# A change to a kernel

A Trainium2 kernel in raw Bass. Each change is traced through the code before it is run; then its result is given, and at the end why.

## The inputs

From the reference program:

~~~python
D_MODEL = 1024
BATCH = 1
SEQ = 256
DEPTH = 1
HEAD_DIM = 64
MIX_WIDTH = D_MODEL
ATTN_HEADS = 6
ATTN_KV_HEADS = 2
ATTN_GROUP = ATTN_HEADS // ATTN_KV_HEADS
ATTN_WIDTH = ATTN_HEADS * HEAD_DIM
ATTN_KV_WIDTH = ATTN_KV_HEADS * HEAD_DIM
WINDOW = 128
BLOCK_Q = 128
N_BUCKETS = 32
MAX_EXACT = N_BUCKETS // 2
MAX_DISTANCE = WINDOW
RWKV_HEADS = 6
RWKV_HEAD_DIM = 64
RWKV_WIDTH = RWKV_HEADS * RWKV_HEAD_DIM
D_DECAY_LORA = 32
D_AAA_LORA = 32
D_MV_LORA = 16
D_GATE_LORA = 64
RWKV_SHIFT_COLS = 3 * RWKV_WIDTH + D_DECAY_LORA + D_AAA_LORA + D_GATE_LORA
MEM_TOKENS = 256
MEM_HEADS = 4
MEM_WIDTH = MIX_WIDTH - ATTN_WIDTH - RWKV_WIDTH
IN_BASE = ATTN_WIDTH + 2 * ATTN_KV_WIDTH + RWKV_SHIFT_COLS + MEM_WIDTH
D_FF = 2816
CONV_WIDTH = 3
EPS = 1e-6
GN_EPS = 64e-5
L2_EPS = 1e-12
MOBA_HEADS = 8
MOBA_HEAD_DIM = 64
MOBA_BLOCK = 256
MOBA_TOPK = 3
MOBA_Q_CHUNK = 64
DIFF_HEADS = 4
DIFF_HEAD_DIM = 64
ATTN_Q_BLOCK = 128
ROPE_THETA = 10000.0
N_GROUPS = 4
EXPERT_TOPK = 2
def setup_inputs(seed=0):
    out = dict(first_inputs(seed))
    for name, value in second_inputs(seed + 1).items():
        if name != "x":
            out[name + "_2"] = value
    return out
def setup_inputs(seed=0):
    import zlib
    import numpy as np
    out = dict(_drawn_inputs(seed))
    spreads = {}
    factors = {'attn_q_norm': 3.748,
     'attn_k_norm': 3.945,
     'attn_sinks': 8.0,
     'rwkv_w2': 2.744,
     'rwkv_k_k': 3.917,
     'rwkv_ln_b': 7.286,
     'mem_norm_g': 5.857,
     'mem_q_norm': 8.0,
     'mem_k_norm': 8.0,
     'conv_b': 3.394,
     'b_ada_2': 3.362,
     'norm1_g_2': 8.0,
     'lambda_q1_2': 8.0,
     'lambda_k1_2': 8.0,
     'lambda_q2_2': 3.106,
     'lambda_k2_2': 7.409,
     'diff_subln_g_2': 8.0,
     'norm2_g_2': 7.447,
     'b_group_2': 8.0,
     'b_expert_2': 22.271,
     'final_g_2': 8.266}
    for name, (base, spread) in spreads.items():
        noise = np.random.default_rng([zlib.crc32(name.encode()), seed]).standard_normal(out[name].shape)
        drawn = base * np.exp(spread * noise) if base else spread * noise
        out[name] = jnp.asarray(drawn.astype(out[name].dtype))
    for name, factor in factors.items():
        out[name] = (out[name] * factor).astype(out[name].dtype)
    return out
~~~

## The kernel

This version passes the check below. Parts that the changes do not touch are left out, as marked.

~~~python
import math
import numpy as np
import concourse.bass as bass
from concourse import mybir
T = 256
D = 1024
NEG = -1.0e30
LAM0 = 0.8 - 0.6 * math.exp(-0.3 * 0)
NSLOT = 32
NE = 32
def const_layout():
    names = [("ident", 128), ("ones", 128), ("perm", 128), ("cos", 256), ("sin", 256),
             ("caus", 128), ("SU", 128), ("IU", 128),
             ("iota", 32), ("key4", 4), ("key32", 32), ("hs", 30), ("hs2", 30), ("OHB", 1024),
# ... lines 15 to 20 left out
def const_table():
# ... lines 22 to 49 left out
    put("iota", np.arange(32)[None, :])
    put("key4", 8 - np.arange(4)[None, :])
    put("key32", 64 - np.arange(32)[None, :])
    hs = np.zeros((128, 30), np.float32)
    hs[:64, 14] = 1
    hs[64:, 15] = 1
    put("hs", hs)
    h2 = np.zeros((128, 30), np.float32)
    h2[:, 14:16] = 1
    put("hs2", h2)
    m = np.arange(384)
    dist = 255 - m
    ok = (dist >= 0) & (dist < 128)
    d = np.maximum(dist, 1).astype(np.float32)
    large = 16 + (np.log(d / np.float32(16)) / np.float32(math.log(8)) * np.float32(16)).astype(np.int32)
    bucket = np.where(dist < 16, np.maximum(dist, 0), np.minimum(large, 31))
    ob = np.zeros((128, 1024), np.float32)
    ob[64:96, 0:384] = (np.arange(32)[:, None] == bucket[None, :]) & ok[None, :]
    ob[0:16] = np.arange(16)[:, None] == np.arange(1024)[None, :] // 64
    put("OHB", ob)
    put("MR", np.where(ok, 0.0, NEG)[None, :].repeat(6, 0), 6)
    return c
PARAMS = [("mix_norm_g", 8), ("mem_norm_g", 8), ("ffn_norm_g", 8), ("norm1_g_2", 8), ("norm2_g_2", 8), ("c_2", 8),
          ("rwkv_mu", 10), ("rwkv_w0", 3), ("rwkv_a0", 3), ("rwkv_k_k", 3), ("rwkv_k_a", 3), ("rwkv_r_k", 3),
          ("rwkv_ln_w", 3), ("rwkv_ln_b", 3), ("diff_subln_g_2", 1),
          ("attn_q_norm", 1), ("attn_k_norm", 1), ("mem_q_norm", 1), ("mem_k_norm", 1),
          ("", 44), ("b_ada_2", 48), ("conv_b", 44), ("conv_w", 132)]
END = object()
SEMS = ["par", "par2", "x", "mem", "cst", "cst2", "bias", "gb", "rt", "fg", "out", "done", "go0", "go1", "go2",
        *[f"ring{i}" for i in range(7)],
        "zero", "pc", "par_v", "nsc", "nve", "npe", "nhi", "nlo", "ht1", "ft2", "fs_v", "fs_a",
        "rp", "rp_sb", "shift", "qp", "qk_sb", "bias_mm", "bias_v", "band", "lam", "lam_e",
        "hs_mm", "hs_v", "hs_r", "qk_sq", "qn_mm", "qn", "kb", "cp", "ada_mm", "ada_sb", "ada_sum", "ada", "md",
        *[f"u{i}_{n}" for i in range(2) for n in ("sc", "v", "e", "tr", "pt", "o", "c")],
        *["t_" + n for n in ("sc", "mx", "e", "n", "tr", "pt", "o", "c", "l")],
        "r_z", "r_mm", "r_lt", "r_lo", "r_kk", "r_kp", "r_L", "r_E", "r_AR", "r_bs", "r_T",
# ... lines 86 to 92 stand in the diff
class Count:
    def __init__(self):
        self.n = 0
    def up(self):
        self.n += 1
        return 1
class Queue:
    def __init__(self, eng):
        self.eng, self.seen = eng, {}
    def wait_ge(self, sem, value):
        if self.seen.get(id(sem), 0) < value:
            self.eng.wait_ge(sem, value)
            self.seen[id(sem)] = value
def block_kernel(nc, A, out):
    from contextlib import ExitStack
    F = mybir.dt.float32
    R = mybir.dt.float32r
    I32 = mybir.dt.int32
    ALU = mybir.AluOpType
    ACT = mybir.ActivationFunctionType
    AX = mybir.AxisListType
    MUL, ADD, SUB, MAX, EQ = ALU.mult, ALU.add, ALU.subtract, ALU.max, ALU.is_equal
    CL, CW = const_layout()
    CA = CL["bo"][0]
    BASE = 16512
    ctx = ExitStack()
    with ctx:
        s = {n: ctx.enter_context(nc.semaphore("s_" + n)) for n in SEMS}
        def sb(name, off, n, dt=F):
            if off + n > 53208:
                raise ValueError(name)
            return nc.alloc_sbuf_tensor_at(name, [128, n], dt, offset=BASE + 4 * off)[:, :]
        def v(ap, n):
            return ap.rearrange("p (n t) -> p n t", n=n)
        def bc(ap, shape):
            return ap.to_broadcast(shape)
        psum_all = ctx.enter_context(nc.psum_tensor("ps", [128, 4096], F))[:, :]
        psum = [psum_all[:, 512 * i:512 * i + 512] for i in range(8)]
        scratch = nc.dram_tensor("bias_scratch", [6, 384], F, kind="Internal")
# ... lines 132 to 210 left out
        OD = sb("od", 51872, 1024)
        mgr = [sb(f"mgr{z}", P1 + 2048 * z, 2048, R) for z in range(2)]
        mg = sb("mg", 36000, 2048)
        sq3 = sb("sq3", 38048, 1024)
        rs3 = sb("rs3", 39072, 512)
# ... lines 216 to 242 left out
        g8, cntf, cnti = sml(108, 1), sml(109, 1), sml(110, 1)
# ... lines 244 to 249 left out
        def col(name, i=0, n=1):
            return par[:, gpos[name] + i:gpos[name] + i + n]
# ... lines 252 to 328 left out
        def half_w(j):
            k = halves[j][1].shape[1]
            n = halves[j][1].shape[2]
            return [sp_r[j % 3][z][:, 0:k * n].rearrange("p (k n) -> p k n", k=k) for z in range(2)]
# ... lines 333 to 344 left out
        free = {b: [] for b in range(8)}
        kv, ka, kp_ = Count(), Count(), Count()
        def take(q, b):
            for w in free[b]:
                q.wait_ge(*w)
            return psum[b]
# ... lines 351 to 356 left out
        def par_pe(q, i, n, b):
            take(q, b)
            q.eng.transpose(psum[b][:, 0:n], rows[0:n, 128 * i:128 * i + 128], ident[0:n, 0:n]).then_inc(s["pc"], 1)
            free[b] = [(s["par_v"], i + 1)]
# ... lines 361 to 363 left out
        def norm_sc(q, n, src, rdy, junk):
            e = q.eng
            for h in range(2):
                for w in rdy[h]:
# ... lines 368 to 372 left out
        def norm_ve(q, n, src, dst, after=()):
# ... lines 374 to 384 left out
        def feat_pe(q, n, src, freed, cols=lambda a, k: a[:, 128 * k:128 * k + 128]):
            for h in range(2):
                q.wait_ge(s["nve"], 6 * n + 3 * h + 3)
                for k in range(0, 8, 4):
                    b = 4 * (n % 2) + 2 * h + k // 4
                    take(q, b)
# ... lines 391 to 393 left out
                    free[b] = [freed(2 * h + k // 4)]
        def feat_ve(q, n, dst, gcol, sem, parts=None):
            e = q.eng
            for h in range(2):
                for k in range(0, 8, 4):
# ... lines 399 to 401 left out
                    e.tensor_tensor(o, v(psum[4 * (n % 2) + i], 4), bc(gcol[:, k:k + 4].unsqueeze(2), [128, 4, 128]), MUL).then_inc(s[sem], 1)
                    if parts is not None:
                        hi, lo = (v(p, 8)[:, k:k + 4, 128 * h:128 * h + 128] for p in parts)
                        q.wait_ge(s["nhi"], 4 * (n - 2) + i + 1)
                        e.tensor_tensor(lo, o, hi.bitcast(F), SUB).then_inc(s["nlo"], 1)
        def hi_sc(q, n, src, parts, sem, per):
            for h in range(2):
                for k in range(0, 8, 4):
                    i = 2 * h + k // 4
                    sl = (slice(None), slice(k, k + 4), slice(128 * h, 128 * h + 128))
                    q.wait_ge(s[sem], per * (i + 1))
                    q.eng.activation(v(parts[0], 8)[sl], v(src, 8)[sl], ACT.Copy).then_inc(s["nhi"], 1)
# ... lines 414 to 418 left out
        def rproj_pe(q):
            q.wait_ge(s["ht1"], 4)
            for i in range(5):
                take(q, i)
# ... lines 423 to 428 left out
                free[i] = [(s["rp_sb"], i + 1)]
        def rproj_sc(q):
            for i in range(5):
                q.wait_ge(s["rp"], i + 1)
                q.eng.activation(v(pz, 10)[:, 2 * i:2 * i + 2, 1:257], v(psum[i], 2), ACT.Copy).then_inc(s["rp_sb"], 1)
        shv, pzv = v(sh, 10), v(pz, 10)
        def shift_ve(q):
# ... lines 436 to 438 left out
            e.tensor_tensor(shv, pzv[:, :, 0:256], pzv[:, :, 1:257], SUB).then_inc(s["shift"], 1)
            q.wait_ge(s["shift"], 1)
            q.wait_ge(s["par_v"], 1)
            e.tensor_tensor(shv, shv, bc(col("rwkv_mu", 0, 10).unsqueeze(2), [128, 10, 256]), MUL).then_inc(s["shift"], 1)
# ... lines 443 to 445 left out
        def qkproj_pe(q):
            q.wait_ge(s["ht1"], 8)
            for i in range(4):
                take(q, i)
# ... lines 450 to 455 left out
                free[i] = [(s["qk_sb"], i + 1)]
# ... lines 457 to 459 left out
            take(q, 4)
# ... lines 461 to 464 left out
            free[4] = [(s["qk_sb"], 5)]
            w = v(chunks["kv", 0].ap, 8)
            take(q, 5)
# ... lines 468 to 471 left out
            free[5] = [(s["qk_sb"], 6)]
        qkv = v(qk, 8)
        def qkproj_sc(q):
            for i in range(4):
                q.wait_ge(s["qp"], i + 1)
                q.eng.activation(qkv[:, 2 * i:2 * i + 2, :], v(psum[i], 2), ACT.Copy).then_inc(s["qk_sb"], 1)
            q.wait_ge(s["qp"], 5)
            q.eng.activation(va, psum[4][:, 0:256], ACT.Copy).then_inc(s["qk_sb"], 1)
            q.wait_ge(s["qp"], 6)
            q.eng.activation(vm, psum[5], ACT.Copy).then_inc(s["qk_sb"], 1)
        def bias_pe(q):
            q.wait_ge(s["par2"], N_PAR2)
            take(q, 7)
            mm(q, psum[7][0:6, 0:384], relb[64:96, 0:6], C["OHB"][64:96, 0:384]).then_inc(s["bias_mm"], 1)
            free[7] = [(s["bias_v"], 1)]
# ... lines 487 to 496 left out
        def band_pe(q):
            q.wait_ge(s["bias"], 32)
            for i, b in enumerate((4, 5, 7)):
                take(q, b)
                mm(q, psum[b], C["rev"], swr[:, 512 * i:512 * i + 512]).then_inc(s["bias_mm"], 1)
                free[b] = [(s["band"], i + 1)]
        def band_sc(q):
            for i, b in enumerate((4, 5, 7)):
                q.wait_ge(s["bias_mm"], 2 + i)
                q.eng.activation(swb[:, 512 * i:512 * i + 512], psum[b], ACT.Copy).then_inc(s["band"], 1)
        def lam_ve(q):
# ... lines 508 to 514 left out
            e.tensor_tensor(lam[:, 4:5], lam[:, 3:4], lam[:, 2:3], SUB).then_inc(s["lam"], 1)
            q.wait_ge(s["lam"], 3)
            e.tensor_scalar(lam[:, 4:5], lam[:, 4:5], -LAM0, None, ADD).then_inc(s["lam"], 1)
# ... lines 518 to 520 left out
        def hsum_pe(q, n, b, tiles, sel, rdy):
            q.wait_ge(*rdy)
            take(q, b)
            for i, a in enumerate(tiles):
                t = mm(q, psum[b][0:16, 0:256], C[sel][:, 14 - 2 * i:30 - 2 * i], a, i == 0, i == len(tiles) - 1)
            t.then_inc(s["hs_mm"], 1)
            free[b] = [(s["hs_v"], 2 * n + 1)]
        def hsum_ve(q, n, b, dst, scale, eps, floor=None):
            e = q.eng
            q.wait_ge(s["hs_mm"], n + 1)
            if floor is None:
                e.tensor_scalar(dst[0:16, 0:256], psum[b][0:16, 0:256], scale, eps, MUL, ADD).then_inc(s["hs_v"], 1)
            else:
                e.tensor_scalar(dst[0:16, 0:256], psum[b][0:16, 0:256], floor, None, MAX).then_inc(s["hs_v"], 1)
            q.wait_ge(s["hs_v"], 2 * n + 1)
            e.reciprocal(dst[0:16, 256:512], dst[0:16, 0:256]).then_inc(s["hs_v"], 1)
        def hsum_sc(q, n, dst):
            q.wait_ge(s["hs_v"], 2 * n + 2)
            q.eng.activation(dst[0:16, 0:256], dst[0:16, 256:512], ACT.Sqrt).then_inc(s["hs_r"], 1)
        def spread(q, o, i, src):
            return mm(q, o, C["OHB"][0:16, 128 * i:128 * i + 128], src[0:16, 0:256])
        GAINS = ["mem_q_norm", "mem_q_norm", "attn_q_norm", "attn_q_norm", "attn_q_norm", "attn_k_norm", "mem_k_norm", "mem_k_norm"]
        def qknorm_pe(q):
            hsum_pe(q, 0, 6, [v(sq1, 8)[:, i, :] for i in range(8)], "hs", (s["qk_sq"], 1))
            q.wait_ge(s["hs_r"], 1)
            for i in range(4):
                take(q, i)
                spread(q, psum[i][:, 0:256], 2 * i, rs1)
                spread(q, psum[i][:, 256:512], 2 * i + 1, rs1).then_inc(s["qn_mm"], 1)
                free[i] = [(s["qn"], 2 * i + 2)]
        def qknorm_ve(q):
# ... lines 552 to 555 left out
            hsum_ve(q, 0, 6, rs1, 1.0 / 64, 1e-6)
            for i in range(4):
                q.wait_ge(s["qn_mm"], i + 1)
                for h in range(2):
                    e.scalar_tensor_tensor(out=qkv[:, 2 * i + h, :], in0=qkv[:, 2 * i + h, :], scalar=col(GAINS[2 * i + h]),
                                           in1=psum[i][:, 256 * h:256 * h + 256], op0=MUL, op1=MUL).then_inc(s["qn"], 1)
        def kb_sc(q):
            q.wait_ge(s["qn"], 6)
            q.eng.activation(kb[0:64, :], qkv[64:128, 5, :], ACT.Copy).then_inc(s["kb"], 1)
            q.eng.activation(kb[64:128, :], qkv[0:64, 5, :], ACT.Copy).then_inc(s["kb"], 1)
# ... lines 566 to 569 left out
        def cpad_sc(q):
            q.wait_ge(s["cp"], 1)
            q.eng.activation(cpv[:, :, 0:1].rearrange("p k o -> p (k o)"), col("c_2", 0, 8), ACT.Silu).then_inc(s["cp"], 1)
        def ada_pe(q):
            for i in range(12):
# ... lines 575 to 578 left out
                take(q, 7)
# ... lines 580 to 595 left out
                free[7] = [(s["ada"], i + 1)]
                yield
        def ada_sc(q):
            for i in range(12):
                q.wait_ge(s["ada_mm"], i + 1)
                q.wait_ge(s["ada_sum"], i - 1)
                q.eng.activation(msb[i % 2], psum[7], ACT.Copy).then_inc(s["ada_sb"], 1)
                yield
                yield
        def ada_ve(q):
            for i in range(12):
# ... lines 607 to 616 left out
                else:
                    o = 8 * part + 4 * (i % 2)
                    q.eng.tensor_tensor(modc[:, o:o + 4], psum[7][:, 0:4], col("b_ada_2", 4 * i, 4), ADD).then_inc(s["ada"], 1)
# ... lines 620 to 639 left out
        def units1_pe(q, i):
            s_sc, s_tr, s_o = s[f"u{i}_sc"], s[f"u{i}_tr"], s[f"u{i}_o"]
            for j in range(5):
# ... lines 643 to 654 left out
                take(q, b0)
                take(q, b1)
# ... lines 657 to 659 left out
                free[b0] = free[b1] = [(s[f"u{i}_v"], V1[i][j] + 1)]
                yield
                q.wait_ge(s[f"u{i}_v"], V1[i][j + 1])
                take(q, b0)
# ... lines 664 to 667 left out
                free[b0] = [(s[f"u{i}_pt"], j + 1)]
# ... lines 669 to 671 left out
                take(q, b1)
# ... lines 673 to 676 left out
                free[b1] = [(s[f"u{i}_c"], j + 1)]
# ... lines 678 to 719 left out
        def units1_sc(q, i):
            e, se = q.eng, s[f"u{i}_e"]
            st = st1[i]
            for j in range(5):
# ... lines 724 to 735 left out
                e.activation(PT_[i][:, 0:2 * w], psum[2 * i][:, 0:2 * w], ACT.Copy).then_inc(s[f"u{i}_pt"], 1)
                yield
                q.wait_ge(s[f"u{i}_o"], j + 1)
                e.activation(catv[:, (6 if kind == "mem" else 0) + pr, 128 * blk:128 * blk + 128], psum[2 * i + 1][:, 0:128], ACT.Copy).then_inc(s[f"u{i}_c"], 1)
# ... lines 740 to 755 left out
        def c3(name):
            return bc(col(name, 0, 3).unsqueeze(2), [128, 3, 256])
# ... lines 758 to 785 left out
        def rwkv_pe(q):
            def bank(*key):
                return take(q, RB_[key])
            def then(key, sem, n):
                free[RB_[key]] = [(s[sem], n)]
# ... lines 791 to 797 left out
            hsum_pe(q, 1, RB_["hs", 1], [v3(bs)[:, i, :] for i in range(3)], "hs", (s["r_kk"], 2))
            q.wait_ge(s["hs_r"], 2)
            for i in range(3):
                spread(q, bank("kk", i)[:, 0:256], i, rs2).then_inc(s["r_mm"], 1)
# ... lines 802 to 916 left out
            hsum_pe(q, 2, RB_["hs", 2], [v3(ysq)[:, i, :] for i in range(3)], "hs", (s["r_c"], 4))
            q.wait_ge(s["hs_r"], 3)
            for i in range(3):
                spread(q, bank("n", i)[:, 0:256], i, rs2).then_inc(s["r_mm"], 1)
                then(("n", i), "r_n", 2 * i + 1)
        def rwkv_sc(q):
# ... lines 923 to 925 left out
            e.activation(lt[32:64, :], shv[32:64, 9, :], ACT.Copy).then_inc(s["r_lt"], 1)
            e.activation(lt[64:128, :], shv[64:128, 9, :], ACT.Sigmoid).then_inc(s["r_lt"], 1)
            for z, (p0, k_, dst, bn) in enumerate(LORA):
                for i in range(3):
                    q.wait_ge(s["r_mm"], RN["lo", z, i])
                    o, b = v3(dst)[:, i, :], rbank("lo", z, i)[:, 0:256]
                    if bn:
                        e.activation(o, b, ACT.Sigmoid, bias=col(bn, i)).then_inc(s["r_lo"], 1)
                    else:
                        e.activation(o, b, ACT.Copy).then_inc(s["r_lo"], 1)
            yield
            hsum_sc(q, 1, rs2)
# ... lines 938 to 951 left out
            for c in range(2):
                q.wait_ge(s["r_mm"], RN["vt", c])
                e.activation(VT[:, 384 * c:384 * c + 384], rbank("vt", c)[:, 0:384], ACT.Copy).then_inc(s["r_T"], 1)
            q.wait_ge(s["r_AR"], 8)
            for z, dst in enumerate((BT, KT_)):
                q.wait_ge(s["r_mm"], RN["bt", z])
                e.activation(dst, rbank("bt", z)[:, 0:384], ACT.Copy).then_inc(s["r_T"], 1)
            yield
            for c in range(2):
# ... lines 961 to 963 left out
                for o in range(2):
                    e.activation(rhs_b.rearrange("p (n o k) -> p n o k", n=3, o=2)[:, :, o, :], v3(rbank("rhs", c, o)[:, 0:192]), ACT.Copy).then_inc(s["r_rhs"], 1)
                yield
                q.wait_ge(s["r_mm"], RN["sa", c])
                e.activation(sa_b, rbank("sa", c)[:, 0:384], ACT.Copy).then_inc(s["r_sa"], 1)
# ... lines 969 to 972 left out
            hsum_sc(q, 2, rs2)
        def rwkv_ve(q):
# ... lines 975 to 980 left out
            hsum_ve(q, 1, RB_["hs", 1], rs2, 1.0, 0.0, floor=1e-24)
# ... lines 982 to 1082 left out
            hsum_ve(q, 2, RB_["hs", 2], rs2, 1.0 / 64, 64e-5)
            for i in range(3):
# ... lines 1085 to 1088 left out
                e.tensor_scalar(y, y, col("rwkv_ln_w", i), col("rwkv_ln_b", i), MUL, ADD).then_inc(s["r_n"], 1)
# ... lines 1090 to 1107 left out
        def wout_pe(q):
# ... lines 1109 to 1111 left out
            for c in range(2):
# ... lines 1113 to 1115 left out
                for h in range(2):
                    b = 2 * c + h
                    take(q, b)
                    for k in range(8):
                        t = mm(q, psum[b], catv[:, k, 128 * h:128 * h + 128], w[:, k, :], k == 0, k == 7)
                    t.then_inc(s["wo_mm"], 1)
                    free[b] = [(s["x1"], b + 1)]
        def wout_ve(q):
            for b in range(4):
                o = x[:, b % 2, 512 * (b // 2):512 * (b // 2) + 512]
                q.wait_ge(s["wo_mm"], b + 1)
                q.eng.tensor_tensor(o, psum[b], o, ADD).then_inc(s["x1"], 1)
        def half_done(j):
            if j in (32, 33):
                return s["dn_mm"], j - 29
            if j < 54:
                return s["half_mm"], j + 1 if j < 32 else j - 1
            if j < 58:
                return s["mg_mm"], 2 * (j - 54) + 2
            return s["o2_mm"], (1, 2, 4, 4)[j - 58]
        def ksplit(j):
            k = halves[j][1].shape[1]
            return slice(0, k // 2), slice(k // 2, k)
        def split_sc(q, j):
            if j >= len(halves):
                return
            name, src = halves[j]
            q.wait_ge(*chunks[name].tok)
            q.wait_ge(*(half_done(j - 3) if j > 2 else (s["r_n"], 8)))
            for ks in ksplit(j):
                q.eng.activation(half_w(j)[0][:, ks, :], src[:, ks, :], ACT.Copy).then_inc(s["hi"], 1)
        def split_ve(q, j, pieces=(0, 1)):
            if j >= len(halves):
                return
            src, w = halves[j][1], half_w(j)
            for z in pieces:
                ks = ksplit(j)[z]
                q.wait_ge(s["hi"], 2 * j + z + 1)
                q.eng.tensor_tensor(w[1][:, ks, :], src[:, ks, :], w[0][:, ks, :].bitcast(F), SUB).then_inc(s["split"], 1)
        def proj3(q, o, w, c0, act_p, k_n):
# ... lines 1156 to 1163 stand in the diff
            for h in range(2):
                for z in range(2):
                    i = 2 * h + z
                    if z == 0:
                        q.wait_ge(s["npe"], 4 * n + i + 1)
                        for k in range(4):
                            t = q.eng.tensor_scalar(v(dst, 8)[:, k, 128 * h:128 * h + 128], v(psum[4 * (n % 2) + i], 4)[:, k, :],
                                                    gcol[:, k:k + 1], shift[:, k:k + 1], MUL, ADD)
                        t.then_inc(s["fs_v"], 1)
                    if parts is not None:
                        hi, lo = (v(p, 8)[:, 4 * z:4 * z + 4, 128 * h:128 * h + 128] for p in parts)
                        q.wait_ge(s["nhi"], 4 * (n - 2) + i + 1)
                        q.eng.tensor_tensor(lo, v(dst, 8)[:, 4 * z:4 * z + 4, 128 * h:128 * h + 128], hi.bitcast(F), SUB).then_inc(s["nlo"], 1)
        def fshift_sc(q, n, dst, gcol, shift, parts=None):
            for h in range(2):
                for z in range(2):
                    i = 2 * h + z
                    o = v(dst, 8)[:, 4 * z:4 * z + 4, 128 * h:128 * h + 128]
                    if z == 1:
                        q.wait_ge(s["npe"], 4 * n + i + 1)
                        q.wait_ge(s["md"], 2)
                        for k in range(4):
                            t = q.eng.activation(o[:, k, :], v(psum[4 * (n % 2) + i], 4)[:, k, :], ACT.Identity,
                                                 scale=gcol[:, 4 + k:5 + k], bias=shift[:, 4 + k:5 + k])
                        t.then_inc(s["fs_a"], 1)
                    if parts is not None:
                        q.wait_ge(s["fs_a" if z else "fs_v"], 2 * (n - 3) + h + 1)
                        q.eng.activation(v(parts[0], 8)[:, 4 * z:4 * z + 4, 128 * h:128 * h + 128], o, ACT.Copy).then_inc(s["nhi"], 1)
        hp = [v(p, 8) for p in hb]
        ap_ = [v(p, 22) for p in ab]
        UBANK = [(4 + j) % 8 for j in range(22)]
        DB = [2, 3, 4, 5]
        def up_pe(q):
            q.wait_ge(s["nlo"], 4)
            for j in range(22):
                q.wait_ge(s["split"], 2 * j + 2)
                b = take(q, UBANK[j])
                for h in range(2):
                    t = proj3(q, b[:, 256 * h:256 * h + 256], half_w(j), 128 * h, hp, 8)
                t.then_inc(s["half_mm"], 1)
                free[UBANK[j]] = [(s["u_ev"], j + 1)]
        def up_sc(q):
            e = q.eng
            for i in range(11):
                U, Uc = v(Uz[i % 2], 4), v(Ub[i % 2], 4)
                for z in range(2):
# ... lines 1210 to 1214 left out
                    e.activation(U[:, 2 * z:2 * z + 2, 2:258], v(psum[UBANK[j]], 2), ACT.Copy).then_inc(s["u_ev"], 1)
                for n, g in enumerate((2 * i, 2 * i + 1, 22 + 2 * i, 23 + 2 * i)):
                    q.wait_ge(s["u_ev"], 2 * i + n // 2 + 1)
                    e.activation(Uc[:, n, :], U[:, n, 2:258], ACT.Identity, scale=col("conv_w", 88 + g), bias=col("conv_b", g)).then_inc(s["u_c"], 1)
# ... lines 1219 to 1221 left out
                e.activation(ap_[0][:, 2 * i:2 * i + 2, :], Uc[:, 0:2, :], ACT.Copy).then_inc(s["a_hi"], 1)
        def up_ve(q):
            e = q.eng
            for i in range(11):
# ... lines 1226 to 1228 left out
                for n, g in enumerate((2 * i, 2 * i + 1, 22 + 2 * i, 23 + 2 * i)):
                    q.wait_ge(s["u_c"], 4 * i + n + 1)
                    e.scalar_tensor_tensor(out=Uc[:, n, :], in0=U[:, n, 1:257], scalar=col("conv_w", 44 + g), in1=Uc[:, n, :], op0=MUL, op1=ADD).then_inc(s["u_v"], 1)
                    q.wait_ge(s["u_v"], 9 * i + 2 * n + 1)
                    e.scalar_tensor_tensor(out=Uc[:, n, :], in0=U[:, n, 0:256], scalar=col("conv_w", g), in1=Uc[:, n, :], op0=MUL, op1=ADD).then_inc(s["u_v"], 1)
# ... lines 1234 to 1237 left out
                e.tensor_tensor(ap_[1][:, 2 * i:2 * i + 2, :], Uc[:, 0:2, :], ap_[0][:, 2 * i:2 * i + 2, :].bitcast(F), SUB).then_inc(s["a_lo"], 1)
        def down_pe(q):
            for b in DB:
                take(q, b)
            def part(c, h, z):
                w = half_w(22 + 2 * c + z)
# ... lines 1244 to 1254 left out
            for h in range(2):
                for z in range(2):
                    q.wait_ge(s["split"], 2 * (32 + z) + 2)
                    part(5, h, z).then_inc(s["dn_mm"], 1)
                    free[DB[2 * h + z]] = [(s["x_ffn"], 2 * h + z + 1)]
# ... lines 1260 to 1270 left out
        def mods_ve(q):
            q.wait_ge(s["ada"], 12)
            q.eng.scalar_tensor_tensor(out=mods[:, 0:8], in0=modc[:, 8:16], scalar=1.0, in1=col("norm1_g_2", 0, 8), op0=ADD, op1=MUL).then_inc(s["md"], 1)
# ... lines 1274 to 1278 left out
        NU = len(UNITS2)
        A_AT = [20 + 3 * u if u < 8 else 44 + 3 * (u - 8) for u in range(NU)]
        ROPES = (0, 1, 2, 3, 6, 7, 8, 9)
        PIECES = range(84)
        NV = [0]
        for f, *_ in UNITS2:
            NV.append(NV[-1] + (2 if f == "moba" else 3))
        VMv, VDv = v(Q[2], 2), v(Q[5], 2)
        omv = [v(p, 4) for p in om]
        ODv = v(OD, 4)
        def unit_at(g):
            return A_AT.index(g) if g in A_AT else None
        def unit2_of(u):
            kind, pr, blk = UNITS2[u]
            nk = 1 + blk
            return kind, pr, blk, nk, 128 * nk, v(P2[u % 3][:, 0:256 * nk], 2)
        def p_bank(h):
            return 6 + h % 2
        def q_half(h):
            return Q[h // 2][:, 512 * (h % 2):512 * (h % 2) + 512]
        def proj2_pe(q):
            for g in PIECES:
                h, part = g // 4, g % 4
                if h < 20:
                    j, b = 34 + h, psum[p_bank(h)]
                    if part == 0:
                        q.wait_ge(s["nlo"], 8)
                        q.wait_ge(s["split"], 2 * j + 2)
                        take(q, p_bank(h))
                    w, n = half_w(j), part // 2
                    o = b[:, 256 * n:256 * n + 256]
                    for k in range(4 * (part % 2), 4 * (part % 2) + 4):
                        if h // 2 in (2, 5):
                            t = mm3(q, o, [a[:, k, 128 * n:128 * n + 128] for a in hp], [p[:, k, :] for p in w], k == 0, k == 7)
                        else:
                            t = mm3(q, o, [p[:, k, 128 * n:128 * n + 128] for p in w], [a[:, k, :] for a in hp], k == 0, k == 7)
# ... lines 1315 to 1320 stand in the diff
                    mm(q, take(q, 5), C["perm"], q_half(h - 1)).then_inc(s["rope_mm"], 1)
                    free[5] = [(s["rope"], 3 * r + 1)]
                u = unit_at(g - 3)
                if u is not None:
                    kind, pr, blk, nk, w, P = unit2_of(u)
                    b = 2 + u % 2
                    q.wait_ge(s["t_n"], NV[u + 1])
                    take(q, b)
                    for hd in range(2 if kind == "moba" else 1):
                        for n in range(nk):
                            t = q.eng.transpose(psum[b][:, 128 * (nk * hd + n):128 * (nk * hd + n) + 128], P[:, hd, 128 * n:128 * n + 128], ident)
                    t.then_inc(s["t_tr"], 1)
                    free[b] = [(s["t_pt"], u + 1)]
                u = unit_at(g)
                if u is not None:
                    kind, pr, blk, nk, w, P = unit2_of(u)
                    qt, kt = (Qv[0], Qv[1]) if kind == "moba" else (Qv[3], Qv[4])
                    q.wait_ge(s["rope"], 12 if kind == "moba" else 24)
                    take(q, 0)
                    take(q, 1)
                    for hd in range(2):
                        t = mm(q, psum[hd][:, 0:w], hrow(qt[:, pr, :], hd)[:, 128 * blk:128 * blk + 128], hrow(kt[:, pr, :], hd)[:, 0:w])
                    t.then_inc(s["t_sc"], 1)
                    free[0] = free[1] = [(s["t_e"], u + 1)]
                u = unit_at(g - 4)
                if u is not None:
                    kind, pr, blk, nk, w, P = unit2_of(u)
                    PT = PT2[u % 2]
                    q.wait_ge(s["t_pt"], u + 1)
                    q.wait_ge(s["q_ev"], 6 if kind == "moba" else 12)
                    take(q, 4)
                    if kind == "moba":
                        for hd in range(2):
                            for n in range(nk):
                                c = 64 * (2 * pr + hd)
                                t = mm(q, psum[4][64 * hd:64 * hd + 64, 0:128], VMv[:, n, c:c + 64],
                                       PT[:, 128 * (nk * hd + n):128 * (nk * hd + n) + 128], n == 0, n == nk - 1)
                        free[4] = [(s["t_l"], u + 1)]
                    else:
                        for n in range(nk):
                            t = mm(q, psum[4][:, 0:128], VDv[:, n, 128 * pr:128 * pr + 128], PT[:, 128 * n:128 * n + 128], n == 0, n == nk - 1)
                        free[4] = [(s["t_c"], u + 1)]
                    t.then_inc(s["t_o"], 1)
        def proj2_sc(q):
            e = q.eng
            for g in PIECES:
                if g % 4 == 0 and 0 < g <= 80:
                    h = g // 4 - 1
                    c, z, b = h // 2, h % 2, v(psum[p_bank(h)], 2)
                    q.wait_ge(*half_done(34 + h))
                    if c in (0, 3):
                        e.activation(Qv[c][:, 2 * z:2 * z + 2, :], b, ACT.Copy, scale=0.125).then_inc(s["q_ev"], 1)
                    elif c in (2, 5):
                        e.activation(v(Q[c], 2)[:, :, 256 * z:256 * z + 256], b, ACT.Copy).then_inc(s["q_ev"], 1)
                    elif c < 6:
                        e.activation(Qv[c][:, 2 * z:2 * z + 2, :], b, ACT.Copy).then_inc(s["q_ev"], 1)
                    else:
                        e.activation(GMv[:, 4 * (c - 6) + 2 * z:4 * (c - 6) + 2 * z + 2, :], b, ACT.Tanh, scale=0.5).then_inc(s["q_ev"], 1)
                u = unit_at(g - 4)
                if u is not None:
                    kind, pr, blk, nk, w, P = unit2_of(u)
                    n = 2 * w if kind == "moba" else w
                    q.wait_ge(s["t_tr"], u + 1)
                    q.wait_ge(s["t_o"], u - 1)
                    e.activation(PT2[u % 2][:, 0:n], psum[2 + u % 2][:, 0:n], ACT.Copy).then_inc(s["t_pt"], 1)
                u = unit_at(g - 5)
                if u is not None:
                    kind, pr, blk, nk, w, P = unit2_of(u)
                    q.wait_ge(s["t_o"], u + 1)
                    e.activation((omv[0] if kind == "moba" else ODv)[:, pr, 128 * blk:128 * blk + 128], psum[4][:, 0:128], ACT.Copy).then_inc(s["t_c"], 1)
                u = unit_at(g - 1)
                if u is not None:
                    kind, pr, blk, nk, w, P = unit2_of(u)
                    st = st2[u % 3]
                    q.wait_ge(s["t_mx"], 2 * u + 2)
                    q.wait_ge(s["t_tr"], u - 2)
# ... lines 1397 to 1402 stand in the diff
            e = q.eng
            cosb = bc(C["cos"].unsqueeze(1), [128, 2, 256])
            sinb = bc(C["sin"].unsqueeze(1), [128, 2, 256])
            for g in PIECES:
                u = unit_at(g - 1)
                if u is not None:
                    kind, pr, blk, nk, w, P = unit2_of(u)
                    q.wait_ge(s["t_sc"], u + 1)
                    for hd in range(2):
                        d = psum[hd][:, w - 128:w]
                        t = e.tensor_tensor(d, d, C["caus"], ADD)
                    t.then_inc(s["t_mx"], 1)
                    q.wait_ge(s["t_mx"], 2 * u + 1)
                    e.tensor_reduce(st2[u % 3][:, 0:2], v(psum_all[:, 0:1024], 2)[:, :, 0:w], AX.X, MAX, negate=True).then_inc(s["t_mx"], 1)
                u = unit_at(g - 6)
                if u is not None and UNITS2[u][0] == "moba":
                    kind, pr, blk, nk, w, P = unit2_of(u)
                    sl = (slice(None), pr, slice(128 * blk, 128 * blk + 128))
                    q.wait_ge(s["t_c"], u + 1)
                    e.tensor_tensor(omv[1][sl], psum[4][:, 0:128], omv[0][sl].bitcast(F), SUB).then_inc(s["t_l"], 1)
                u = unit_at(g - 2)
                if u is not None:
                    kind, pr, blk, nk, w, P = unit2_of(u)
                    st = st2[u % 3]
                    rc = st[:, 4:6]
                    q.wait_ge(s["t_e"], u + 1)
                    e.reciprocal(rc, st[:, 2:4]).then_inc(s["t_n"], 1)
                    q.wait_ge(s["t_n"], NV[u] + 1)
                    if kind == "moba":
                        e.tensor_tensor(P, P, bc(rc.unsqueeze(2), [128, 2, w]), MUL).then_inc(s["t_n"], 1)
                    else:
                        q.wait_ge(s["lam"], 4)
                        e.tensor_scalar(P[:, 1, :], P[:, 1, :], rc[:, 1:2], lam[:, 4:5], MUL, MUL).then_inc(s["t_n"], 1)
                        q.wait_ge(s["t_n"], NV[u] + 2)
                        e.scalar_tensor_tensor(out=P[:, 0, :], in0=P[:, 0, :], scalar=rc[:, 0:1], in1=P[:, 1, :], op0=MUL, op1=ADD).then_inc(s["t_n"], 1)
                if g % 4 == 2 and g // 4 - 1 in ROPES:
                    h = g // 4 - 1
                    r = ROPES.index(h)
                    qv = v(q_half(h), 2)
                    q.wait_ge(s["rope_mm"], r + 1)
                    q.wait_ge(s["rope"], 3 * r)
                    e.tensor_tensor(rtv, v(psum[5], 2), sinb, MUL).then_inc(s["rope"], 1)
# ... lines 1445 to 1450 stand in the diff
        mgv = v(mg, 8)
        MB_ = {("m", z, n): (2 * z + 4 * z + n // 2 + 2) % 8 for z in range(2) for n in range(0, 8, 2)}
        ALL2 = [(s["t_c"], NU), (s["t_l"], 8)]
        def merge_pe(q, z, src):
            for n in range(0, 8, 2):
                j = 54 + 2 * z + n // 4
                q.wait_ge(s["split"], 2 * j + 2)
                b = MB_["m", z, n]
                take(q, b)
                for h in range(2):
                    t = proj3(q, psum[b][:, 256 * h:256 * h + 256], half_w(j), 128 * (n % 4 + h), src, 4)
# ... lines 1462 to 1486 stand in the diff
                if n % 4 == 2:
# ... lines 1488 to 1498 stand in the diff
                o = slice(256 * n, 256 * n + 512)
# ... lines 1500 to 1511 stand in the diff
                q.wait_ge(s["mg_mm"], 4 + n // 2 + 1)
                e.scalar_tensor_tensor(out=gv, in0=gv, scalar=1.0, in1=psum[MB_["m", 1, n]], op0=ADD, op1=MUL).then_inc(s["mg_v"], 1)
                q.wait_ge(s["mg_v"], 5 + n)
                e.tensor_tensor(mg[:, o], mg[:, o], gv, ADD).then_inc(s["mg_v"], 1)
                q.wait_ge(s["mg_hi"], n // 2 + 1)
                e.scalar_tensor_tensor(out=mgr[1][:, o], in0=mg[:, o], scalar=0.5, in1=mgr[0][:, o].bitcast(F), op0=MUL, op1=SUB).then_inc(s["mg_lo"], 1)
                if n % 4 == 2:
                    split_ve(q, 59 + n // 4)
# ... lines 1520 to 1532 stand in the diff
                take(q, OB[2 + h])
                for z in range(2):
                    q.wait_ge(s["split"], 2 * (60 + z) + 2)
                    t = tokens3(q, psum[OB[2 + h]][:, 256 * z:256 * z + 256], half_w(60 + z), mgp, h)
                t.then_inc(s["o2_mm"], 1)
                free[OB[2 + h]] = [(s["x_mix"], 5 + 2 * h)]
        def out2_sc(q):
            split_sc(q, 61)
        def out2_ve(q):
            e = q.eng
            split_ve(q, 61)
            for n in range(4):
                c, h = n // 2, n % 2
                o = x[:, h, 512 * c:512 * c + 512]
                q.wait_ge(s["o2_mm"], 2 if c == 0 else 3 + h)
                q.wait_ge(s["x_mix"], 2 * n)
                e.tensor_tensor(gt, psum[OB[n]], gb[0][:, 512 * c:512 * c + 512], MUL).then_inc(s["x_mix"], 1)
                q.wait_ge(s["x_mix"], 2 * n + 1)
                e.tensor_tensor(o, o, gt, ADD).then_inc(s["x_mix"], 1)
        w36v = v(w36, 8)
        lgv = v(lg, 2)
        rw = Count()
        def router_gp(q):
            e = q.eng
            q.wait_ge(s["mg_lo"], 4)
            e.dma_start(w36v[:, :, 0:4], A["w_group_2"][0, :, :].rearrange("(p k) n -> p k n", p=128)).then_inc(s["rt"], 16)
            e.dma_start(w36v[:, :, 4:36], A["w_expert_2"][0, :, :].rearrange("(p k) n -> p k n", p=128)).then_inc(s["rt"], 16)
            e.dma_start(b36[:, 0:4], bc(A["b_group_2"], [128, 4])).then_inc(s["rt"], 16)
            e.dma_start(b36[:, 4:36], bc(A["b_expert_2"], [128, 32])).then_inc(s["rt"], 16)
        ro = [0]
        def rget(n):
            o = ro[0]
            ro[0] += 2 * n
            return v(RT[:, o:o + 2 * n], 2)
        mxg, ohg, ktg, kmg, nmg, eeg, gw = rget(1), rget(4), rget(4), rget(1), rget(1), rget(4), rget(1)
# ... lines 1568 to 1571 left out
        def router_pe(q):
# ... lines 1573 to 1575 left out
            take(q, 4)
# ... lines 1577 to 1581 left out
            take(q, 5)
# ... lines 1583 to 1588 left out
            free[4] = free[5] = [(s["rt_w"], 2)]
# ... lines 1590 to 1672 left out
        def moe_pe(q, table, first):
            fr = {b: list(free[b]) if first else [] for b in range(8)}
# ... lines 1675 to 1755 left out
        def moe_sc(q):
# ... lines 1757 to 1774 left out
            for e_ in range(NE):
                if e_ + 1 < NE:
                    gate_up(e_ + 1)
                if e_ == 0:
                    for n in range(4):
                        q.wait_ge(s["m_pw_t"], n + 1)
                        e.activation(PwTv[:, 4 * (n % 2):4 * (n % 2) + 4, 128 * (n // 2):128 * (n // 2) + 128], v(psum[ROT["w", n // 2, n % 2]], 4),
                                     ACT.Copy).then_inc(s["m_pw"], 1)
# ... lines 1783 to 1787 left out
                e.activation(hts[e_ % 2], psum[6][:, 0:128], ACT.Copy).then_inc(s["m_ht"], 1)
# ... lines 1789 to 1792 left out
                for j in (1, 3):
                    e.activation(ost[g % 2][r:r + 32, 256 * j:256 * j + 256], psum[7][32 * j:32 * j + 32, 0:256], ACT.Copy).then_inc(s["m_os_a"], 1)
# ... lines 1795 to 1891 left out
        def _(e):
# ... lines 1893 to 1896 left out
            for ch in chunks.values():
                if ch.before is not None:
                    q.wait_ge(*used(ch.before))
                elif ch.slot_no in (3, 4, 5):
                    q.wait_ge(s["o2_mm"], 4)
                elif ch.slot_no == 6:
                    q.wait_ge(s["mg_lo"], 4)
# ... lines 1904 to 1911 left out
        def _(e):
# ... lines 1913 to 1922 left out
            hsum_sc(q, 0, rs1)
# ... lines 1924 to 1941 left out
            norm_sc(q, 4, x, [[(s["x_mix"], 6)], [(s["x_mix"], 8)]], junk3)
# ... lines 1943 to 1948 left out
        def _(e):
# ... lines 1950 to 1952 left out
            feat_ve(q, 0, hT1, col("mix_norm_g", 0, 8), "ht1")
            norm_ve(q, 1, v(Xm, 2), Xn, [(s["npe"], 4)])
            feat_ve(q, 1, mT, col("mem_norm_g", 0, 8), "ht1")
# ... lines 1956 to 1968 left out
            feat_ve(q, 2, ht2, col("ffn_norm_g", 0, 8), "ft2", hb)
# ... lines 1970 to 2030 left out
_INS = ["x", "mem", "rel_bias", "mix_norm_g", "w_in", "attn_q_norm", "attn_k_norm", "attn_sinks", "rwkv_mu", "rwkv_w0",
# ... lines 2032 to 2034 left out
        "diff_subln_g_2", "w_proj_moba_2", "w_proj_diff_2", "w_out_2", "norm2_g_2", "w_group_2", "b_group_2", "w_expert_2",
# ... lines 2036 to 2049 left out
~~~

## The check

Each version is built for the chip and then run in the instruction-level simulator with its race detector on. The run must end, and the outputs must be finite and agree with the reference within bounds. A version can fail by a data race, a semaphore race, a deadlock, NaN or inf, wrong values, a read of memory that it has not written, or a refusal by the build. The simulator fills memory that was never written with NaN and refuses most reads of bytes that still belong to an earlier tile.

## Change 1, to the kernel above

~~~diff
--- before.py
+++ after.py
@@ -86,7 +86,7 @@
         "r_m", "r_x", "r_t", "r_u", "r_rhs", "r_sa",
         "r_y", "r_st", "r_c", "r_n", "wo_mm", "x1",
         "hi", "split", "half_mm", "u_z", "u_ev", "u_c", "u_v", "u_s", "a_hi", "a_lo", "dn_mm", "x_ffn", "q_ev", "rope_mm", "rope",
-        "od_sq", "mg_mm", "mg_v", "mg_hi", "mg_lo", "od_mm", "od_n", "od_hi", "o2_mm", "x_mix",
+        "od_sq", "mg_mm", "mg_v", "mg_hi", "mg_lo", "od_mm", "od_n", "od_hi", "od_lo", "o2_mm", "x_mix",
         "rt_mm", "rt_v", "rt_n", "rt_e", "rt_w",
         *["m_" + n for n in ("P", "g_mm", "xg_v", "xg_a", "pw_v", "pw_t", "pw", "gu", "sg", "hh", "tr", "ht",
                                                 "dn", "os_a", "os_v", "cb", "y")], "m_rk", "f_a", "f_v"]
@@ -1156,8 +1156,10 @@
             for k in range(k_n):
                 t = mm3(q, o, [p[:, k, c0:c0 + 128] for p in w], [a[:, k, :] for a in act_p], k == 0, k == k_n - 1)
             return t
-        def tokens3(q, o, w, act_p, h):
+        def tokens3(q, o, w, act_p, h, rdy=lambda k: ()):
             for k in range(8):
+                for sem, n in rdy(k):
+                    q.wait_ge(sem, n)
                 t = mm3(q, o, [a[:, k, 128 * h:128 * h + 128] for a in act_p], [p[:, k, :] for p in w], k == 0, k == 7)
             return t
         def fshift_ve(q, n, dst, gcol, shift, parts=None):
@@ -1315,6 +1317,14 @@
                     if part == 3:
                         t.then_inc(s["half_mm"], 1)
                         free[p_bank(h)] = [(s["q_ev"], h + 1)]
+                if g == 79:
+                    hsum_pe(q, 3, 0, [sq3[:, 256 * i:256 * i + 256] for i in range(4)], "hs2", (s["od_sq"], 1))
+                if g == 83:
+                    q.wait_ge(s["hs_r"], 4)
+                    for i in range(4):
+                        b = take(q, i // 2)
+                        spread(q, b[:, 256 * (i % 2):256 * (i % 2) + 256], i, rs3).then_inc(s["od_mm"], 1)
+                    free[0], free[1] = [(s["od_n"], 2)], [(s["od_n"], 4)]
                 if part == 1 and h - 1 in ROPES:
                     r = ROPES.index(h - 1)
                     q.wait_ge(s["q_ev"], h)
@@ -1397,6 +1407,8 @@
                     for hd in range(2):
                         t = e.activation(P[:, hd, :], psum[hd][:, 0:w], ACT.Exp, bias=st[:, hd:hd + 1], accum_out=st[:, 2 + hd:3 + hd])
                     t.then_inc(s["t_e"], 1)
+                if g == 81:
+                    hsum_sc(q, 3, rs3)
                 if g % 4 == 0 and 0 < g <= 80:
                     split_sc(q, 33 + g // 4 + 3)
         def proj2_ve(q):
@@ -1445,6 +1457,12 @@
                     e.tensor_tensor(qv, qv, cosb, MUL).then_inc(s["rope"], 1)
                     q.wait_ge(s["rope"], 3 * r + 2)
                     e.tensor_tensor(qv, qv, rtv, ADD).then_inc(s["rope"], 1)
+                if g == 77:
+                    q.wait_ge(s["t_c"], NU)
+                    e.tensor_tensor(sq3, OD, OD, MUL).then_inc(s["od_sq"], 1)
+                    e.tensor_scalar(g8, col("diff_subln_g_2"), 1.0 - LAM0, None, MUL).then_inc(s["od_sq"], 1)
+                if g == 80:
+                    hsum_ve(q, 3, 0, rs3, 1.0 / 128, 1e-6)
                 if g % 4 in (1, 2) and 0 < g // 4 <= 20:
                     split_ve(q, 33 + g // 4 + 3, (g % 4 - 1,))
         odv = [v(p, 4) for p in odr]
@@ -1462,25 +1480,18 @@
                 t.then_inc(s["mg_mm"], 1)
                 free[b] = [(s["mg_v"], n // 2 + 1 if z == 0 else 5 + n)]
         def mix_pe(q):
-            hsum_pe(q, 3, 0, [sq3[:, 256 * i:256 * i + 256] for i in range(4)], "hs2", (s["od_sq"], 1))
             for w in ALL2:
                 q.wait_ge(*w)
             merge_pe(q, 0, omv)
-            q.wait_ge(s["hs_r"], 4)
-            for i in range(4):
-                b = (6, 7, 0, 1)[i]
-                spread(q, take(q, b)[:, 0:256], i, rs3).then_inc(s["od_mm"], 1)
-                free[b] = [(s["od_n"], 2 * i + 1)]
-            q.wait_ge(s["od_n"], 8)
+            q.wait_ge(s["od_lo"], 4)
             merge_pe(q, 1, odv)
         def mix_sc(q):
             e = q.eng
-            hsum_sc(q, 3, rs3)
+            for i in range(4):
+                q.wait_ge(s["od_n"], i + 1)
+                e.activation(odv[0][:, i, :], ODv[:, i, :], ACT.Copy).then_inc(s["od_hi"], 1)
             split_sc(q, 57)
             split_sc(q, 58)
-            for i in range(4):
-                q.wait_ge(s["od_n"], 2 * i + 1)
-                e.activation(odv[0][:, i, :], ODv[:, i, :], ACT.Copy).then_inc(s["od_hi"], 1)
             for n in range(0, 8, 2):
                 q.wait_ge(s["mg_v"], 6 + n)
                 e.activation(mgr[0][:, 256 * n:256 * n + 512], mg[:, 256 * n:256 * n + 512], ACT.Copy, scale=0.5).then_inc(s["mg_hi"], 1)
@@ -1488,11 +1499,14 @@
                     split_sc(q, 59 + n // 4)
         def mix_ve(q):
             e = q.eng
-            for w in ALL2:
-                q.wait_ge(*w)
-            e.tensor_tensor(sq3, OD, OD, MUL).then_inc(s["od_sq"], 1)
-            hsum_ve(q, 3, 0, rs3, 1.0 / 128, 1e-6)
-            e.tensor_scalar(g8, col("diff_subln_g_2"), 1.0 - LAM0, None, MUL).then_inc(s["od_sq"], 1)
+            q.wait_ge(s["od_sq"], 2)
+            for i in range(4):
+                q.wait_ge(s["od_mm"], i + 1)
+                e.scalar_tensor_tensor(out=ODv[:, i, :], in0=ODv[:, i, :], scalar=g8, in1=psum[i // 2][:, 256 * (i % 2):256 * (i % 2) + 256],
+                                       op0=MUL, op1=MUL).then_inc(s["od_n"], 1)
+            for i in range(4):
+                q.wait_ge(s["od_hi"], i + 1)
+                e.tensor_tensor(odv[1][:, i, :], ODv[:, i, :], odv[0][:, i, :].bitcast(F), SUB).then_inc(s["od_lo"], 1)
             for n in range(0, 8, 2):
                 q.wait_ge(s["mg_mm"], n // 2 + 1)
                 q.wait_ge(s["q_ev"], 20)
@@ -1500,12 +1514,6 @@
                 e.scalar_tensor_tensor(out=mg[:, o], in0=GM[:, o], scalar=1.0, in1=psum[MB_["m", 0, n]], op0=ADD, op1=MUL).then_inc(s["mg_v"], 1)
                 if n % 4 == 2:
                     split_ve(q, 57 + n // 4)
-            q.wait_ge(s["od_sq"], 2)
-            for i in range(4):
-                q.wait_ge(s["od_mm"], i + 1)
-                e.scalar_tensor_tensor(out=ODv[:, i, :], in0=ODv[:, i, :], scalar=g8, in1=psum[(6, 7, 0, 1)[i]][:, 0:256], op0=MUL, op1=MUL).then_inc(s["od_n"], 1)
-                q.wait_ge(s["od_hi"], i + 1)
-                e.tensor_tensor(odv[1][:, i, :], ODv[:, i, :], odv[0][:, i, :].bitcast(F), SUB).then_inc(s["od_n"], 1)
             for n in range(0, 8, 2):
                 o = slice(256 * n, 256 * n + 512)
                 gv = GM[:, 2048 + 256 * n:2048 + 256 * n + 512]
@@ -1520,13 +1528,12 @@
         mgp = [v(p, 8) for p in mgr]
         OB = [0, 1, 2, 3]
         def out2_pe(q):
-            q.wait_ge(s["mg_lo"], 4)
             for h in range(2):
                 take(q, OB[h])
             for z in range(2):
                 q.wait_ge(s["split"], 2 * (58 + z) + 2)
                 for h in range(2):
-                    t = tokens3(q, psum[OB[h]][:, 256 * z:256 * z + 256], half_w(58 + z), mgp, h)
+                    t = tokens3(q, psum[OB[h]][:, 256 * z:256 * z + 256], half_w(58 + z), mgp, h, lambda k: [(s["mg_lo"], k // 2 + 1)])
                 t.then_inc(s["o2_mm"], 1)
             for h in range(2):
                 free[OB[h]] = [(s["x_mix"], 2 * h + 1)]
~~~

### Trace

1. Hunks in order.
- SEMS: adds `od_lo`.
- `tokens3`: optional waits per k.
- `proj2_pe`: `hsum_pe` n=3 into bank 0 at g=79; four `spread` matmuls at g=83 into banks 0,0,1,1 (column halves), new `free[0]`, `free[1]` on `od_n` 2, 4.
- `proj2_sc`: `hsum_sc(q, 3, rs3)` at g=81.
- `proj2_ve`: at g=77 writes `sq3` and `g8`; at g=80 `hsum_ve` on bank 0 into `rs3`.
- `mix_pe`: loses hsum and spreads; waits `od_lo` 4.
- `mix_sc`: `odv[0]` copies moved first, waiting `od_n` i+1.
- `mix_ve`: loses the `ALL2` waits; normalisation and `odv[1]` moved to the top, in two loops.
- `out2_pe`: `mg_lo` 4 replaced by `mg_lo` k//2+1.

2. Unit schedule. `UNITS2` is left out. `rope` 24, `t_l` 8 and four pairs times two blocks per kind give NU=16, with `A_AT` = 20..41 for u<8 and 44..65 for u=8..15. Last unit: scores at g=65, exp at g=66, transpose g=68, output g=69, copy to `ODv` at g=70 with `t_c`=16. The vector wait `t_c` NU at g=77 needs only steps up to g=70, so it can be met and it orders the read of `OD`.

3. Deadlock in the new chain. PE g=79 waits `od_sq` 1 (vector g=77). Vector g=80 waits `hs_mm` 4 (PE g=79). Scalar g=81 waits `hs_v` 8 (vector g=80). PE g=83 waits `hs_r` 4 (scalar g=81). Every wait points to a smaller g. Vector `split_ve` at g=77, 78 (j=55) needs `hi` from scalar g=76, which needs `half_done(52)`, h=18, PE g=75. At g=81, 82 (j=56) it needs scalar g=80, needing `half_done(53)`, PE g=79. No cycle forms.

4. Bank 0 for hsum. `take(q, 0)` waits `free[0]` = `t_e` 16, the exp reads of the last unit; the vector's mask and reduce precede those through `t_mx` 32. The matmuls write partitions 0:16, columns 0:256; the group opens with `i == 0`. `free[0]` becomes `hs_v` 7, and the g=83 `take(q, 0)` waits it (also covered by `hs_r` 4). Bank 1 waits `t_e` 16. These reuses are closed.

5. Banks 0 and 1 for the spreads. PE issues, with no wait between them:
- i=0: writes `psum[0][:, 0:256]`, `od_mm`=1
- i=1: `take(q, 0)` again, but `free[0]` is still `hs_v` 7, already seen; writes `psum[0][:, 256:512]`, `od_mm`=2
- i=2: `psum[1][:, 0:256]`, `od_mm`=3
- i=3: `psum[1][:, 256:512]`, `od_mm`=4.

`mix_ve` trip i=0: `q.wait_ge(s["od_mm"], 1)`, then reads `psum[0][:, 0:256]` over all 128 partitions. What orders that read against the i=1 matmul into the same bank? The vector's earlier waits are `od_sq` 2, `hi` for j=56, `hs_mm` 4: none comes from a PE instruction after spread 0. PE's i=1 matmul waits for nothing from the vector after `hs_v` 8, which `hs_r` 4 covers. The pair is unordered in both directions. Trip i=1 waits `od_mm` 2 and is clean for bank 0. Trip i=2 waits 3 and reads bank 1 while spread 3 may be writing bank 1: the same gap. Trip i=3 waits 4, clean.

The columns are disjoint. The Trainium skill, "PSUM — Partial Sum Buffer", states that a TensorE write and a VectorE read on one bank and quadrant collide even at disjoint columns, and that the guard must be by bank, not address. Both accesses span 128 partitions, so all quadrants are shared. The old code gave each spread its own bank (6, 7, 0, 1), and `qknorm_pe` increments `qn_mm` only on the second spread of a bank. The new code does neither. This is a PSUM bank conflict, and the missing order holds on every schedule.

6. Written bits. Each spread is a single matmul; a second first-matmul in the bank clears bits, not data, so columns 0:256 keep their values. No accumulation is lost.

7. Earlier writes of `sq3` (words 38048..39072) and `rs3` (39072..39584). These now happen at g=77, g=80 and g=81, inside proj2, rather than after it. Does a live buffer (`Q`, `P2`, `PT2`, `GM`, `rtv`) alias those words? Those allocations are left out; not decided here. The removed `ALL2` wait on `t_l` 8 concerns the vector's own earlier instructions, and `t_c` 16 is kept at g=77.

8. `od_sq` counts. Two increments from consecutive vector instructions; PE waits 1 for `sq3`, the vector waits 2 for `g8` before the pointer read. In the old code `hsum_ve` with its waits stood between them; now they are adjacent. The vector queue is strict FIFO, so value 1 is taken as the `sq3` instruction; the detector might object, a small chance. The write-after-read on `OD` (square read, then in-place scaling) is closed by `od_sq` 2.

9. `od_n`, `od_hi`, `od_lo`. `od_n` now reaches 4 only; scalar waits 1..4, matching. Vector `od_hi` waits 1..4 also order its own `ODv` writes through the scalar. PE waits `od_lo` 4 before `merge_pe(q, 1, odv)`. `MB_` for z=0, n=0,2,4,6 gives banks 2,3,4,5; for z=1, (8+n//2) mod 8 gives 0,1,2,3. Banks 0 and 1 are taken on `od_n` 2 and 4, both reachable. The `odr` writes now come before merge 0 finishes; the allocation of `odr` is left out, so an alias cannot be tested.

10. Mix order. Scalar: `od_n` (needs `od_mm`, PE g=83), then `split_sc(57)` waits `half_done(54)` = `mg_mm` 2, which needs splits 54 (done in proj2). `split_sc(58)` waits `mg_mm` 4, needing split 55. Merge 1 needs j=56, 57; `split_ve(57)` comes at n=2 of the first vector loop, after `od_lo`. All reachable.

11. `out2_pe`. k=0,1 read `mgp` columns 0:512 of `mgr`, written at n=0 with `mg_lo`=1; k=6,7 need `mg_lo`=4. `mg_lo` follows `mg_hi`, so the high half is covered. `take(q, 0)`, `take(q, 1)` wait `mg_v` 5 and 7, produced without out2. `split` 118 (j=58) comes from `split_ve(58)` in the first loop. By the end of the first `tokens3`, `mg_lo` 4 is seen, which serves all later calls.

12. Weighing. No deadlock, count error or illegal operand appears. The printed lines show an unordered TensorE write and VectorE read in bank 0 (spread 1 against trip 0), repeated in bank 1. The bytes are disjoint, so a detector working purely on bytes could let it through, but bank conflicts are part of the check. Possible aliasing of `sq3`, `rs3` or `odr` with a live buffer, if nothing orders the accesses, would also be a data race. The forecast is a failure by data race at the start of `mix_ve`.

Verdict before the run: it fails with a data race (chance of passing: 14 in 100).

### Result

The version failed with a data race.

~~~text
PsumBankConflict: PSUM bank conflict (core 0): DVE READ(ps) and the earlier PE WRITE(ps) both use PSUM bank 0, partitions 0-31, and nothing orders them: the earlier instruction is PE instruction #3280 and engine DVE is only synchronized with PE instructions through #3279.
Prior Instruction I-7940 :  PE Matmult out=[dt.float32@ps_set+256:[[4096, 128], [1, 256]]] in=[dt.float32@rs3_160_set:[[512, 16], [1, 256]], dt.float32@cst_55_set+1536:[[2432, 16], [1, 128]]] start_tensor_calc=True stop_tensor_calc=True tile_size=(32, 128) tile_position=(0, 0)  update:S[s_od_mm]++1
Current Instruction I-3472 : DVE TensorScalarPtr wait:S[s_od_mm]>=1 out=[dt.float32@od_155_set:[[1024, 128], [1, 256]]] in=[dt.float32@od_155_set:[[1024, 128], [1, 256]], dt.float32@small_57_set+108:[[160, 128], [1, 1]], dt.float32@ps_set:[[4096, 128], [1, 256]]] op0=AluOpType.mult reverse0=False op1=AluOpType.mult reverse1=False apply_transpose=False is_tensor_scalar_addr=False is_scalar_tensor_tensor=True is_tensor_tensor_scan=False negate_second_output=False  update:S[s_od_n]++1
~~~

## Trying a fix

Step 5 found this fault. PE #3280, the Matmult at `ps_set+256`, is spread 1; #3279 is spread 0, the only one covered by the DVE wait `s_od_mm` >= 1. A repair must make each bank's first read wait for its second spread: counts 2, 2, 4, 4. This also mends trip 2 in bank 1.

~~~diff
--- before.py
+++ after.py
@@ -1502,5 +1502,5 @@
             q.wait_ge(s["od_sq"], 2)
             for i in range(4):
-                q.wait_ge(s["od_mm"], i + 1)
+                q.wait_ge(s["od_mm"], 2 * (i // 2) + 2)
                 e.scalar_tensor_tensor(out=ODv[:, i, :], in0=ODv[:, i, :], scalar=g8, in1=psum[i // 2][:, 256 * (i % 2):256 * (i % 2) + 256],
                                        op0=MUL, op1=MUL).then_inc(s["od_n"], 1)
~~~

Both spreads of a bank now complete before the vector engine reads it. PE needs nothing from `mix_ve` to issue the four spreads, so waits for 2 and 4 add no cycle, and the later merge takes keep `od_n` 2 and 4. No count changes. What remains is aliasing through the left-out allocations: the earlier writes of `sq3`, `rs3` or `odr` could meet a live buffer, which this first fault may have hidden. A pass is likelier. Chance of passing: 77 in 100.

The patched version passed the check.

The run confirms that waits of 2, 2, 4, 4 clear the conflict in bank 0 and that nothing else trips the check; the patched version was not run on a chip. The patch cures the fault. It gives up only the overlap of a bank's first read with its second spread, which is the conflict itself. The word "must" in the try is too strong: a bank of its own for each spread, as before the change, also removes the shared bank. Raising `od_mm` only on each bank's second spread, as `qknorm_pe` does with `qn_mm`, is another place to mend; the waits would then be for 1, 1, 2, 2.

## Why change 1 failed

The rule comes from the Trainium skill, "PSUM — Partial Sum Buffer": a TensorE write and a VectorE read in one bank and quadrant must be ordered, even at disjoint columns.

Before the change each spread had its own bank, `(6, 7, 0, 1)[i]`, so a wait for the reader's own spread was enough. A chip would be harmed too: where the two accesses overlap in time, the skill page gives `PSUM_COLLISION`, status 1004 and mostly wrong read data.

The trace in hindsight. Step 5 decided it: it holds, for the pair and for the bank rule. Step 2 inferred NU=16 with `UNITS2` left out. Steps 7 and 9 left aliasing of `sq3`, `rs3` and `odr` open, the allocations of the live proj2 buffers and of `odr` itself being left out. The patched version differs only in the `od_mm` wait, so those doubts, and step 8's doubt about two adjacent `od_sq` increments, do not trip the checker; that pass settles nothing about the chip. The bank 1 gap of step 5 is absent from the patched version. Step 12's doubt about a byte-only detector is settled: the message reports by bank.

To carry over. When a change packs several matmul outputs into one PSUM bank, check every VectorE or ScalarE reader against every matmul that writes the same bank and quadrant, not just the one that wrote its own columns: each such matmul must either be complete before the read, for example by a wait on its count or on a later matmul's, or be held back until the read is done.
